# A change to a kernel

A Trainium2 kernel in Tile. Each change is traced through the code before it is run; then its result is given, and at the end why.

## The inputs

From the reference program:

~~~python
D_MODEL = 1024
BATCH = 1
SEQ = 512
DEPTH = 2
N_MIXERS = 2
N_HEADS = 4
QK_DIM = D_MODEL // (2 * N_HEADS)
V_DIM = D_MODEL // N_HEADS
CHUNK = 128
GATE_CAP = 15.0
CONV_WIDTH = 3
D_FF = 4 * D_MODEL
EPS = 1e-6
N_MLSTM_LAYERS = (DEPTH + 1) // 2
N_CONV_LAYERS = DEPTH // 2
QK_COLS = N_HEADS * QK_DIM
MLSTM_IN = 2 * QK_COLS + 2 * D_MODEL + 2 * N_HEADS
CONV_IN = 3 * D_MODEL
DEPTH_2 = 1
GRID_W = 64
CTX_LEN = 256
H_A = 8
KV_A = 2
G_A = H_A // KV_A
DH_A = 64
WINDOW = 128
BLOCK = 128
BAND = BLOCK + 2 * WINDOW
H_B = 8
NOPE_B = 64
ROPE_B = 32
V_B = 64
Q_RANK = 384
KV_RANK = 256
MLA_SCALE = (NOPE_B + ROPE_B) ** -0.5
W_QA = H_A * DH_A
W_KA = KV_A * DH_A
W_VA = KV_A * DH_A
IN_WIDTHS = (W_QA, W_KA, W_VA, Q_RANK, KV_RANK, ROPE_B)
IN_DIM = sum(IN_WIDTHS)
SPLIT_POINTS = tuple(int(v) for v in np.cumsum(IN_WIDTHS)[:-1])
MIX_DIM = H_A * DH_A + H_B * V_B
N_EXPERTS = 16
CAP_FACTOR = 2
D_FF_2 = 512
ROPE_BASE = 10000.0
_drawn_inputs = setup_inputs
def setup_inputs(seed=0):
    out = dict(first_inputs(seed))
    for name, value in second_inputs(seed + 1).items():
        if name != "x":
            out[name + "_2"] = value
    return out
def setup_inputs(seed=0):
    import zlib
    import numpy as np
    out = dict(_drawn_inputs(seed))
    spreads = {}
    factors = {'ctx_2': 7.424,
     'c_ctx_2': 3.073,
     'b_mod_2': 8.0,
     'norm_attn_2': 8.0,
     'norm_ffn_2': 8.0,
     'sink_2': 8.0,
     'q_norm_2': 8.0,
     'kv_norm_2': 8.0,
     'w_q_up_2': 6.826}
    for name, (base, spread) in spreads.items():
        noise = np.random.default_rng([zlib.crc32(name.encode()), seed]).standard_normal(out[name].shape)
        drawn = base * np.exp(spread * noise) if base else spread * noise
        out[name] = __import__('jax').numpy.asarray(drawn.astype(out[name].dtype))
    for name, factor in factors.items():
        out[name] = (out[name] * factor).astype(out[name].dtype)
    return out
~~~

## The kernel

This version passes the check below. Parts that the changes do not touch are left out, as marked.

~~~python
from contextlib import ExitStack
import numpy as np
import concourse.bass as bass
import concourse.tile as tile
from concourse import mybir
from concourse._compat import with_exitstack
F32 = mybir.dt.float32
F32R = mybir.dt.float32r
BF = mybir.dt.bfloat16
I32 = mybir.dt.int32
AF = mybir.ActivationFunctionType
OP = mybir.AluOpType
AX = mybir.AxisListType
PSUM = bass.MemoryType.PSUM
S = 512
D = 1024
KD = D // 128
NH = 4
DFF = 4 * D
EPS = 1e-6
NEG = -1e30
class Net:
    def __init__(self, ctx, tc, a):
        self.ctx, self.tc, self.nc, self.a = ctx, tc, tc.nc, a
        self.cst = ctx.enter_context(tc.tile_pool(name="cst", bufs=1))
        self.smp = ctx.enter_context(tc.tile_pool(name="smp", bufs=1))
# ... lines 27 to 30 left out
    def open_sb(self, name, bufs, side=None):
        g = self.tc.tile_pool(name=name, bufs=2, reuse_waits="tile", side=side)
        self.pools[name] = g
        pool = g.__enter__()
        for tag, n in bufs.items():
            self.tags[tag] = (pool, n)
    def open_ps(self, name, n):
        self.nps = n
        self.psn = name
        self.pools["ps"] = self.tc.tile_pool(name=name, bufs=n, space=PSUM, reuse_waits="tile")
        self.ps = self.pools["ps"].__enter__()
    def close(self, key):
        self.pools.pop(key).__exit__(None, None, None)
    def t(self, shape, dt=F32, tag="t"):
        self.n += 1
        pool, bufs = self.tags[tag]
        return pool.tile(shape, dt, name=f"{tag}{self.n}", tag=tag, bufs=bufs)
    def p(self, shape=(128, 512), dt=F32):
        self.n += 1
        return self.ps.tile(list(shape), dt, name=f"ps{self.n}", tag="ps", bufs=self.nps)
    def p2(self):
        self.n += 1
        return self.ps.tile([128, 1024], F32, name=f"pw{self.n}", tag="pw", bufs=2)
    def c(self, shape, dt=F32, name=None):
        self.n += 1
# ... lines 56 to 62 stand in the diff
            raw = self.t([128, k, n], tag="raw")
            nc.sync.dma_start(raw, src.rearrange("(k p) n -> p k n", p=128))
        out = []
        kk = min(k, 1024 // n)
        for k0 in range(0, k, kk):
            h = self.t([128, kk, n], F32R, tag=tags[0])
            lo = self.t([128, kk, n], F32R, tag=tags[1])
            nc.scalar.copy(h, raw[:, k0:k0 + kk])
            (eng or nc.vector).tensor_sub(lo, raw[:, k0:k0 + kk], h.bitcast(F32))
            out += [(h[:, j], lo[:, j]) for j in range(kk)]
        return out
    def mm3(self, out, st, mv, first, last):
        mm = self.nc.tensor.matmul
        mm(out, st[0], mv[0], start=first, stop=False)
        mm(out, st[0], mv[1], start=False, stop=False)
        mm(out, st[1], mv[0], start=False, stop=last)
    def split(self, src, g, n=S):
        nc = self.nc
        h = self.t([128, n], F32R, tag="op")
        lo = self.t([128, n], F32R, tag="op")
        if g is None:
            nc.scalar.copy(h, src)
            nc.vector.tensor_sub(lo, src, h.bitcast(F32))
        else:
            nc.scalar.activation(h, src, AF.Copy, scale=g)
            nc.vector.scalar_tensor_tensor(lo, src, g, h.bitcast(F32), op0=OP.mult, op1=OP.subtract)
        return h, lo
    def consts(self):
        nc, a = self.nc, self.a
        self.ident = self.c([128, 128], name="ident")
        nc.sync.dma_start(self.ident, a["k_ident"])
        self.identb = self.c([128, 128], BF, name="identb")
        nc.vector.tensor_copy(self.identb, self.ident)
        self.ones = self.c([128, 1], name="ones")
        nc.vector.memset(self.ones, 1.0)
# ... lines 98 to 100 left out
    def vectors(self):
# ... lines 102 to 117 left out
        nc.tensor.transpose(pv[:, 0:64], v1[0:64], self.ident[0:64, 0:64])
        nc.vector.tensor_copy(vc[:, 0:64], pv[:, 0:64])
        def rest():
            pv = self.p()
            nc.tensor.transpose(pv[:, 0:48], v3[0:48], self.ident[0:48, 0:48])
            nc.tensor.transpose(pv[:, 128:197], v2[0:69], self.ident[0:69, 0:69])
# ... lines 124 to 129 left out
    def rstd_cols(self, ms, w, scale):
        v = self.nc.vector
        s, y, q = (self.sm([128, w]) for _ in range(3))
        v.tensor_scalar(s, ms, scale, EPS, op0=OP.mult, op1=OP.add)
        if self.logs:
            self.nc.scalar.activation(y, ms, AF.Ln, scale=scale, bias=self.eps)
            self.nc.scalar.activation(y, y, AF.Exp, scale=-0.5)
            v.tensor_mul(q, y, y)
            v.scalar_tensor_tensor(q, q, -0.5, s, op0=OP.mult, op1=OP.mult)
            v.scalar_tensor_tensor(y, q, 1.5, y, op0=OP.add, op1=OP.mult)
            return y
        b = self.sm([128, w], I32)
        v.tensor_scalar(b, s.bitcast(I32), 1, None, op0=OP.logical_shift_right)
        v.tensor_scalar(y.bitcast(I32), b, -1.0, 1597463007.0, op0=OP.mult, op1=OP.add)
        for _ in range(3):
            v.tensor_mul(q, y, y)
            v.scalar_tensor_tensor(q, q, -0.5, s, op0=OP.mult, op1=OP.mult)
            v.scalar_tensor_tensor(y, q, 1.5, y, op0=OP.add, op1=OP.mult)
        return y
    HALF = (slice(0, 256), slice(256, 512))
    class Sumsq:
        def __init__(self, net, n=8):
# ... lines 152 to 158 stand in the diff
            i = self.cnt[lo]
            for h in range(lo, hi):
                self.cnt[h] += 1
# ... lines 162 to 168 stand in the diff
    def rstd(self, acc, d=D, n=4, copy=True):
        cols, pc = self.colsum(acc, d, n)
        return cols, self.bcast_rows(cols, n, copy, pc if n < 4 else None)
    def colsum(self, acc, d=D, n=4, fold=None):
        nc = self.nc
        pc = self.p()
        for c in range(n):
            nc.tensor.matmul(pc[:, c:c + 1], acc[:, c * 128:(c + 1) * 128], self.ones, start=True, stop=True)
        if fold is None:
            return self.rstd_cols(pc[:, :n], n, 1.0 / d), pc
        f, f2 = fold
        ms = self.sm([128, n])
        nc.vector.tensor_mul(ms, pc[:, :n], f2)
        cols = self.rstd_cols(ms, n, 1.0)
        nc.vector.tensor_mul(cols, cols, f)
        return cols, pc
    def factor(self, cols, power):
        v = self.nc.vector
        f, f2 = cols, self.sm([128, 4])
        if power == 2:
            f = self.sm([128, 4])
            v.tensor_mul(f, cols, cols)
        v.scalar_tensor_tensor(f2, f, 1.0 / D, f, op0=OP.mult, op1=OP.mult)
        return f, f2
    def bcast_rows(self, cols, n, copy=True, pb=None, tag="t"):
# ... lines 194 to 196 left out
        for c in range(n):
            nc.tensor.transpose(pb[:, o + c * 128:o + (c + 1) * 128], cols[:, c:c + 1].to_broadcast([128, 128]), self.ident)
        if not copy:
            return pb[:, o:o + n * 128]
        rb = self.t([128, n * 128], tag=tag)
        nc.scalar.copy(rb, pb[:, o:o + n * 128])
# ... lines 203 to 213 left out
    def start(self, first):
        nc, xt = self.nc, self.xt
        ops = []
        for k in range(KD):
            pt = self.p()
            for c in range(4):
                nc.tensor.transpose(pt[:, c * 128:(c + 1) * 128], xt[c, k // 4][:, (k % 4) * 128:(k % 4) * 128 + 128], self.ident)
            ops.append(self.split(pt, self.g(0, 0, k)))
            (nc.scalar.copy if k % 2 else nc.vector.tensor_copy)(self.x[:, k], pt)
            first(k, ops[k])
        ssq = self.sm([128, 8])
        for c in range(4):
            for h in range(2):
                sq = self.t([128, 512])
                nc.scalar.activation(sq, xt[c, h], AF.Square, accum_out=ssq[:, 2 * c + h:2 * c + h + 1])
        ss = self.sm([128, 4])
        sv = ssq.rearrange("p (c h) -> p c h", h=2)
        nc.vector.tensor_add(ss, sv[:, :, 0], sv[:, :, 1])
        return ops, self.rstd_cols(ss, 4, 1.0 / D)
    class Boundary:
        def __init__(self, net, mm, evac, y, ss, gpost, gnext=None, fold=None, squares=True):
            self.net, self.mm, self.evac, self.y, self.ss, self.gpost, self.gnext = net, mm, evac, y, ss, gpost, gnext
            self.fold = fold
            self.sq = [None] * KD if squares else None
            self.ops = [(net.t([128, S], F32R, tag="op"), net.t([128, S], F32R, tag="op")) for _ in range(KD)] if gnext else None
            self.acc = net.t([128, S], tag="acc") if squares else None
# ... lines 240 to 242 left out
        def colsum(self, hf):
            fold = self.fold and [f[:, 2 * hf:2 * hf + 2] for f in self.fold]
            self.c = self.net.colsum(self.ss.acc[:, self.net.HALF[hf]], n=2, fold=fold)
        def bcast(self):
            self.rb = self.net.bcast_rows(self.c[0], 2, False, self.c[1])
        def residual(self, hf, ks):
            net, nc = self.net, self.net.nc
            sl = net.HALF[hf]
            for k in ks:
                t = net.t([128, 256], tag="th")
                nc.vector.scalar_tensor_tensor(t, self.y[k][:, sl], self.gpost(k), self.rb, op0=OP.mult, op1=OP.mult)
                xk = net.x[:, k, sl]
                if self.ops is None:
                    (nc.vector if k % 2 else nc.gpsimd).tensor_add(xk, xk, t)
                else:
                    nc.vector.tensor_add(xk, xk, t)
                    h, lo = self.ops[k][0][:, sl], self.ops[k][1][:, sl]
                    nc.scalar.activation(h, xk, AF.Copy, scale=self.gnext(k))
# ... lines 261 to 266 left out
        def squares(self, hf, eng=None):
# ... lines 268 to 276 left out
    def boundary(self, mm, evac, y, ss, gpost, gnext, wnext, fold=None, late=False):
# ... lines 278 to 304 left out
        cols, _ = self.colsum(b.acc)
        return b.ops, ps, lambda: cols
    def boundary_out(self, mm, evac, y, ss, gpost, fill, fold):
# ... lines 308 to 325 left out
        ca, _ = self.colsum(b.acc[:, self.HALF[0]], n=2)
# ... lines 327 to 331 left out
    def gemm(self, p, wp, cs, ops, nk=KD, sl=None):
        for k in range(nk):
            o = ops[k] if sl is None else (ops[k][0][:, sl], ops[k][1][:, sl])
            self.mm3(p, (wp[k][0][:, cs], wp[k][1][:, cs]), o, k == 0, k == nk - 1)
    def mlstm(self):
# ... lines 337 to 345 left out
        ops, cols = self.start(first)
# ... lines 347 to 356 left out
        cs = self.cs = self.c([128, 2, KD], name="csilu")
# ... lines 358 to 367 left out
        nc.scalar.activation(z, z, AF.Tanh, scale=1.0 / 15.0, bias=bg15)
# ... lines 369 to 414 left out
        pc = self.p()
# ... lines 416 to 456 left out
        def values(h):
# ... lines 458 to 460 left out
            tokmajor(1024 + h * 256, lambda c, o: nc.scalar.activation(v[c // 2][:, c % 2, 0:256], o, AF.Copy,
                                                                       scale=cols[:, c:c + 1]))
            return v
        def gate_o(h):
            og = [self.t([128, 2, 256], tag="og") for _ in range(2)]
            tokmajor(2048 + h * 256, lambda c, o: nc.scalar.activation(og[c // 2][:, c % 2], o, AF.Sigmoid,
                                                                       scale=cols[:, c:c + 1]))
            return og
        def stage_b(h, P, qi, kw, v):
# ... lines 470 to 473 left out
            for c in range(4):
# ... lines 475 to 490 left out
                sq = self.t([128, 256])
# ... lines 492 to 503 left out
        def stage_c(h, num, comb, og):
            pT = [self.p() for _ in range(2)]
# ... lines 506 to 523 left out
    def out_proj(self, w, ops, gpost, gnext, wnext, fold=None):
        nc = self.nc
        y, ss = [], self.Sumsq(self)
# ... lines 527 to 548 left out
        return self.boundary(mm, evac, y, ss, gpost, gnext, wnext, fold, late=True)
    def mlp(self, l, ops, pu0, gpost, gnext, wnext, filler, fill=None):
# ... lines 551 to 555 left out
        ss = self.Sumsq(self)
        N = (slice(0, 128), slice(128, 256))
        def act(u, src):
            t = self.t([128, S])
            nc.scalar.activation(t, src, AF.Relu)
            sq = self.t([128, S])
            nc.scalar.activation(sq, t, AF.Square)
            h, lo = u
# ... lines 564 to 628 left out
    def conv(self, ops, pc0, cols):
# ... lines 630 to 633 left out
        for j in range(4):
            if j == 0:
                pc = pc0[0:2]
            else:
                wc = self.wpiece(w[:, D + j * 256:D + (j + 1) * 256], KD, 256)
                pc = [self.p() for _ in range(2)]
# ... lines 640 to 649 left out
            pbs = [self.p() for _ in range(2)]
            for hh in range(2):
                self.gemm(pbs[hh], wb, N[hh], ops)
            cx = []
            for hh in range(2):
                t1 = self.t([128, S])
                nc.scalar.copy(t1, pc[hh])
                nc.vector.tensor_mul(t1, t1, px[hh])
                cx.append(t1)
            if j == 0:
                fold = self.factor(cols(), 1)
                c2 = self.sm([128, 4])
                nc.vector.tensor_mul(c2, fold[0], fold[0])
                rb2 = self.bcast_rows(c2, 4, tag="rb")
            for hh in range(2):
# ... lines 665 to 670 left out
                nc.scalar.activation(yv, u[:, 0:S], AF.Copy, scale=self.wconv(0, kk))
                nc.vector.scalar_tensor_tensor(yv, u[:, 1:S + 1], self.wconv(1, kk), yv, op0=OP.mult, op1=OP.add)
                nc.vector.scalar_tensor_tensor(yv, u[:, 2:S + 2], self.wconv(2, kk), yv, op0=OP.mult, op1=OP.add)
# ... lines 674 to 676 left out
    def small_weights(self, src, k, n, pad, tag):
# ... lines 678 to 680 left out
        nc.sync.dma_start(raw[:, :, pad:], src.rearrange("(k p) n -> p k n", p=128))
        h = self.t([128, k, pad + n], F32R, tag=tag)
        lo = self.t([128, k, pad + n], F32R, tag=tag)
        nc.scalar.copy(h, raw)
        nc.vector.tensor_sub(lo, raw, h.bitcast(F32))
        return [(h[:, i], lo[:, i]) for i in range(k)]
    def block1(self):
# ... lines 688 to 691 left out
        self.open_sb("W", {"raw": 3, "wh": 4, "wl": 4}, side="right")
        self.open_sb("Q", {"op": 28, "t": 16, "th": 6, "acc": 2, "rb": 1})
# ... lines 694 to 699 left out
        self.cmask = self.t([128, 512], BF, tag="one1")
# ... lines 701 to 726 left out
        g = lambda l, n: (lambda k: self.g(l, n, k))
        wu, wc = a["w_mlp_up"], a["w_in_conv"][0]
        nx = self.out_proj(a["w_out_mlstm"][0], hops, g(0, 1), g(0, 2), [wu[0][:, 0:256], wu[0][:, 256:512]])
        self.close("P1")
        self.open_sb("P2", {"b4": 4, "u": 4})
        self.open_sb("R2", {"wkr": 2}, side="right")
        filler = self.mods()
        nx = self.mlp(0, *nx[:2], g(0, 3), g(1, 0), [wc[:, D:D + 256], wc[:, 2 * D:2 * D + 256]], filler)
        hops, fold = self.conv(*nx)
        nx = self.out_proj(a["w_out_conv"][0], hops, g(1, 1), g(1, 2), [wu[1][:, 0:256], wu[1][:, 256:512]], fold)
        return self.mlp(1, *nx[:2], g(1, 3), None, [], filler, self.ctx_gemms())
    def mods(self):
        nc, a = self.nc, self.a
# ... lines 740 to 747 stand in the diff
                nc.tensor.matmul(p[32 * i:32 * i + 32, 0:256], ones, a_, start=True, stop=True, tile_position=(0, 32 * i),
                                 skip_group_check=True)
            t = self.t([128, 256])
            nc.scalar.copy(t, p[:, 0:256])
            return t
        def columns(t, j, nv):
            p = self.p()
            for f in range(2):
                nc.tensor.transpose(p[:, f * 128:f * 128 + 128], t[:, f * 128:f * 128 + 128], self.ident)
            col = p[:, 0:256].rearrange("p (f i r) -> p f i r", f=2, i=4)[:, :, :, 0]
            if nv == 2:
                for jj in range(2):
                    nc.vector.tensor_copy(self.mod[:, 2 * j - 2 + 2 * jj:2 * j + 2 * jj], col[:, :, 2 * jj:2 * jj + 2])
            else:
                nc.vector.tensor_copy(self.mod[:, 2 * j - 6:2 * j + 2, 0].rearrange("p (i f) -> p f i", f=2), col)
        sums, t = [], None
        for j in range(24):
# ... lines 765 to 767 left out
            if nv == 2:
                acc = [pair[:, 0], pair[:, 1]]
            else:
                acc = [pair[:, len(sums) % 2]]
            sums += acc
            for hf in range(2):
                raw = self.t([128, 4, 256], tag="b4")
                nc.sync.dma_start(raw, a["w_mod_2"][0][hf * 512:(hf + 1) * 512, j * 256:(j + 1) * 256].rearrange("(k p) n -> p k n", p=128))
                for v in range(nv):
                    for k in range(4):
                        c = cs[:, v, hf * 4 + k:hf * 4 + k + 1]
                        if hf + k == 0:
                            o = nc.vector.tensor_scalar(acc[v], raw[:, k], c, None, op0=OP.mult)
                            if v == 0 and j % 2 == 0:
                                self.tc.keep_in_program_order(o)
                        else:
                            nc.vector.scalar_tensor_tensor(acc[v], raw[:, k], c, acc[v], op0=OP.mult, op1=OP.add)
# ... lines 785 to 793 left out
        nc.vector.tensor_add(self.mod, self.mod, self.vc[:, 128:176][:, :, None].to_broadcast([128, 48, 2]))
        self.A = self.c([128, 8, 3], name="modA")
        na, nf = self.vc[:, 88:96], self.vc[:, 96:104]
        for i, (sc, g) in enumerate(((self.mod[:, 8:16, 0], na), (self.mod[:, 8:16, 1], na), (self.mod[:, 32:40, 0], nf))):
            nc.vector.scalar_tensor_tensor(self.A[:, :, i], sc, 1.0, g, op0=OP.add, op1=OP.mult)
        ssq = self.sm([128, 4])
        cin = a["ctx_2"][0].rearrange("(c p) (h d) -> c h p d", p=128, h=2)
        xt = {}
        for c in range(2):
            for h in range(2):
                xt[c, h] = self.t([128, 512], tag="u")
                nc.sync.dma_start(xt[c, h], cin[c, h])
                sq = self.t([128, 512])
                nc.scalar.activation(sq, xt[c, h], AF.Square, accum_out=ssq[:, 2 * c + h:2 * c + h + 1])
        self.wkr = self.small_weights(a["w_in_2"][0][:, 1408:1440], KD, 32, 64, "wkr")
        ss = self.sm([128, 2])
        sv = ssq.rearrange("p (c h) -> p c h", h=2)
        nc.vector.tensor_add(ss, sv[:, :, 0], sv[:, :, 1])
        cols = self.rstd_cols(ss, 2, 1.0 / D)
# ... lines 813 to 818 left out
        for k2 in range(KD // 2):
            o = self.t([128, 2, 2, 256], F32R, tag="b4")
            pt = self.p()
            for i in range(2):
                k = k2 * 2 + i
                for c in range(2):
                    nc.tensor.transpose(pt[:, i * 256 + c * 128:i * 256 + c * 128 + 128],
                                        xt[c, k // 4][:, (k % 4) * 128:(k % 4) * 128 + 128], self.ident)
                pi = pt[:, i * 256:i * 256 + 256]
                A, sh = self.A[:, k, 1:2], self.mod[:, k, 1:2]
                t = self.t([128, 256], tag="th")
                nc.vector.tensor_scalar(t, pi, A, sh, op0=OP.mult, op1=OP.add)
                nc.scalar.copy(o[:, i, 0], t)
# ... lines 832 to 834 left out
    def lat_ops(self, cols, step):
        nc = self.nc
        rb = self.t([128, S], tag="rb")
        ops = [(self.t([128, S], F32R, tag="op"), self.t([128, S], F32R, tag="op")) for _ in range(KD)]
        pb = self.bcast_rows(cols[0], 2, False)
        for hf in range(2):
            sl = self.HALF[hf]
            nc.scalar.copy(rb[:, sl], pb)
            for k in range(KD):
                t = self.t([128, 256])
                nc.vector.scalar_tensor_tensor(t, self.x[:, k, sl], self.A[:, k, 0:1], rb[:, sl], op0=OP.mult, op1=OP.mult)
                h, lo = ops[k][0][:, sl], ops[k][1][:, sl]
# ... lines 847 to 853 left out
    def rope(self, src, ti, rows=slice(0, 128), add=True):
# ... lines 855 to 866 left out
    def ctx_gemms(self):
# ... lines 868 to 871 left out
        pc, pr, pk = (self.p() for _ in range(3))
# ... lines 873 to 882 left out
    def norm_ops(self, src, d, gcols, width, tag, out):
        nc = self.nc
        acc = None
        for s in src:
            sq = self.t([128, width])
            nc.scalar.activation(sq, s, AF.Square)
            if acc is None:
                acc = sq
# ... lines 891 to 893 left out
        cols, pc = self.colsum(acc, d, width // 128)
        yield
        rb = self.bcast_rows(cols, width // 128, False)
        for i, s in enumerate(src):
# ... lines 898 to 900 left out
            lo = self.t([128, width], F32R, tag=tag)
# ... lines 902 to 918 left out
    def attention_in(self, cols):
# ... lines 920 to 937 left out
        pl = [self.p() for _ in range(4)]
# ... lines 939 to 944 left out
        pc, pr, pk = self.pctx
# ... lines 946 to 1007 left out
    class Unit:
        def __init__(self, net, out, i, kts, values, scores, sink=None):
# ... lines 1010 to 1030 left out
        def norm(self):
# ... lines 1032 to 1035 left out
            ri = net.sm([128, 2])
# ... lines 1037 to 1039 left out
        def turn(self):
# ... lines 1041 to 1045 left out
            for gi, grp in enumerate(groups):
                pt = net.p()
# ... lines 1048 to 1054 left out
        def back(self):
# ... lines 1056 to 1060 left out
            for m, kt in enumerate(self.kts):
                for e in range(2):
                    nc.tensor.matmul(o[e * 64:e * 64 + 64], self.values(kt, e), self.PT[e, m], start=m == 0, stop=m == n - 1,
                                     tile_position=(0, e * 64), skip_group_check=True)
# ... lines 1065 to 1087 left out
    def wsub(self, src, k, hs, es, tags=("ws", "ws", "ws")):
# ... lines 1089 to 1093 left out
        def rest():
            h = self.t([128, k, n], F32R, tag=tags[1])
            lo = self.t([128, k, n], F32R, tag=tags[2])
# ... lines 1097 to 1101 left out
    def attention(self):
# ... lines 1103 to 1105 left out
        scale = 96 ** -0.5
# ... lines 1107 to 1127 left out
        def prep(pair):
            if pair % 2 == 0:
                wr = self.wsub(wq, 3, slice(pair * 2, pair * 2 + 4), rot)
# ... lines 1131 to 1133 left out
            if pair % 2 == 0:
                wr = wr()
# ... lines 1136 to 1142 left out
            self.gemm(pq, wn, slice(0, 128), self.cqn, 3)
            q[pair] = []
            for e in range(2):
# ... lines 1146 to 1149 left out
                nc.scalar.activation(qh[nope], pq[rows], AF.Copy, scale=scale)
                nc.vector.scalar_tensor_tensor(ql[nope], pq[rows], scale, qh[nope].bitcast(F32), op0=OP.mult, op1=OP.subtract)
                qr = self.t([96, S], tag="qr")
                nc.vector.tensor_add(qr[rot], rq[pair][0][Q], rq[pair][1][Q])
                nc.scalar.activation(qh[rot], qr[rot], AF.Copy, scale=scale)
                nc.vector.scalar_tensor_tensor(ql[rot], qr[rot], scale, qh[rot].bitcast(F32), op0=OP.mult, op1=OP.subtract)
# ... lines 1156 to 1158 left out
            self.gemm(pkc[:, 0:256], wkn, slice(0, 128), self.ckn_c, 2)
            self.gemm(pkl, wkn, slice(0, 128), self.ckn, 2)
            for e in range(2):
                rows = slice(e * 64, e * 64 + 64)
                kh, kl = kb[pair % 2][e]
                for src, sl in ((pkc[rows, 0:256], slice(0, 256)), (pkl[rows], slice(256, 768))):
                    nc.scalar.copy(kh[nope, sl], src)
                    nc.vector.tensor_sub(kl[nope, sl], src, kh[nope, sl].bitcast(F32))
# ... lines 1167 to 1204 left out
        def first_out():
            h, lo = (self.t([128, KD, 128], F32R, tag=tag) for tag in ("ha", "la"))
            src = a["w_out_2"][0][:, 0:128].rearrange("(h k p) n -> h p k n", h=2, p=128)
            for i in range(2):
                raw = self.t([128, 4, 128])
                nc.sync.dma_start(raw, src[i])
                sl = slice(4 * i, 4 * i + 4)
                nc.scalar.copy(h[:, sl], raw)
                nc.vector.tensor_sub(lo[:, sl], raw, h[:, sl].bitcast(F32))
            self.wo = [(h[:, i], lo[:, i]) for i in range(KD)]
# ... lines 1215 to 1220 left out
                units[n - 1].norm()
            for f in extra.get(n, ()):
                f()
            if 0 <= n - lag < len(units):
                units[n - lag].turn()
            if n - lag - 1 >= 0:
                units[n - lag - 1].back()
        return [units[4 * j + 3].out["ops"] for j in range(8)]
    def attention_out(self, oops):
        nc, a = self.nc, self.a
        w = a["w_out_2"][0]
        cs = [slice(0, 128)] + [slice(128 + 256 * j, min(384 + 256 * j, D)) for j in range(4)]
        piece = lambda j: self.wpiece(w[:, cs[j]], KD, cs[j].stop - cs[j].start)
        wps = [self.wo, piece(1)]
        wr = self.t([128, KD, 16], tag="wr")
        nc.sync.dma_start(wr, a["w_router_2"][0].rearrange("(k p) e -> p k e", p=128))
        wa = self.t([128, KD, 16], tag="wr")
        nc.gpsimd.tensor_tensor(wa, wr, self.A[:, :, 2][:, :, None].to_broadcast([128, KD, 16]), op=OP.mult)
# ... lines 1239 to 1251 stand in the diff
            self.gemm(p, wps[j], slice(c0, c0 + 128), oops)
            if k == 1:
                pw = self.p()
                for i in range(KD):
                    nc.tensor.matmul(pw[:, 0:16], self.mod[:, 24 + i, 0:1].to_broadcast([128, 128]), wr[:, i],
                                     start=i == 0, stop=i == KD - 1)
# ... lines 1258 to 1290 stand in the diff
        self.mv = self.t([128, 4, 8, 6], F32R, tag="mv")
        nc.gpsimd.tensor_copy(self.mv[:, :, :, 0:2], self.tok[:, S:S + 4][:, :, None, None].to_broadcast([128, 4, 8, 2]))
# ... lines 1293 to 1327 stand in the diff
        self.onehots(0)
        for pr in range(2):
            self.slots(pr)
            self.fetch(pr)
    def onehots(self, q):
        self.oh[q] = [self.t([128, 256], F32R, tag="oh") for _ in range(4)]
        for c in range(4):
            self.nc.vector.tensor_tensor(
                self.oh[q][c].rearrange("p (e s) -> p e s", s=64),
                self.tok[:, 1:65][:, None, :].to_broadcast([128, 4, 64]),
                self.rank[:, c, 4 * q:4 * q + 4][:, :, None].to_broadcast([128, 4, 64]), op=OP.is_equal)
    def slots(self, pr):
# ... lines 1340 to 1350 left out
    def fetch(self, pr):
        self.g[pr] = self.t([128, D], tag="wl")
        self.nc.gpsimd.indirect_dma_start(out=self.g[pr], out_offset=None, in_=self.h2d,
                                          in_offset=bass.IndirectOffsetOnAxis(ap=self.slot[pr][2], axis=0))
    def moe_loads(self):
# ... lines 1356 to 1359 left out
        cols = lambda pr, dh: [v(wd, e)[:, :, dh * 512:dh * 512 + 512] for e in (2 * pr, 2 * pr + 1)]
        for pr in range(8):
            src = rows(wg, 0)
            if pr == 7:
                src += cols(6, 0) + cols(6, 1) + rows(wg, 1) + rows(wu, 0) + rows(wu, 1)
            else:
                src += rows(wg, 1)
                for hf in range(2):
                    src += rows(wu, hf) + (cols(pr - 1, hf) if pr else [])
            for ap in src:
# ... lines 1370 to 1377 left out
    def moe(self, loads, out):
        nc, a = self.nc, self.a
        def feed(pr):
            xs = self.t([128, KD, 128], tag="xs")
            g = self.g.pop(pr)
            for hf in range(2):
                p = self.p()
                for j in range(4):
                    k = hf * 4 + j
                    nc.tensor.transpose(p[:, j * 128:(j + 1) * 128], g[:, k * 128:(k + 1) * 128], self.ident)
                for j in range(4):
                    k = hf * 4 + j
                    A, sh, pk = self.A[:, k, 2:3], self.mod[:, 24 + k, 0:1], p[:, j * 128:(j + 1) * 128]
                    if j % 2:
                        nc.scalar.activation(xs[:, k], pk, AF.Identity, scale=A, bias=sh)
                    else:
                        nc.vector.tensor_scalar(xs[:, k], pk, A, sh, op0=OP.mult, op1=OP.add)
                yield xs
        def scatter(dh, ys, oT):
            for k in range(dh * 4, dh * 4 + 4):
# ... lines 1398 to 1401 left out
                nc.vector.scalar_tensor_tensor(self.x[:, k], p, self.mod[:, 40 + k, 0:1], self.x[:, k], op0=OP.mult, op1=OP.add)
        def third(aT, r, n=512):
            py = self.p()[:, 0:n]
            for f in range(4):
                for e in range(2):
                    nc.tensor.matmul(py[e * 64:e * 64 + 64], aT[:, f, e * 64:e * 64 + 64], r[e][:, f], start=f == 0, stop=f == 3,
                                     tile_position=(0, e * 64))
            return py
        def down(aT, val):
            py = third(aT, [next(loads) for e in range(2)])
            h = self.t([128, 512], F32R, tag="ys")
            lo = self.t([128, 512], F32R, tag="ys")
            nc.scalar.activation(h, py, AF.Copy, scale=val)
            nc.vector.scalar_tensor_tensor(lo, py, val, h.bitcast(F32), op0=OP.mult, op1=OP.subtract)
            return h, lo
# ... lines 1417 to 1420 left out
        def half(p, hf):
            r = [next(loads) for e in range(2)]
            for k in range(hf * 4, hf * 4 + 4):
                for e in range(2):
                    nc.tensor.matmul(p[e * 64:e * 64 + 64], xs[:, k, e * 64:e * 64 + 64], r[e][:, k % 4], start=k == 0, stop=k == 7,
                                     tile_position=(0, e * 64))
        def inner(sg):
            pt = self.p()
            for f in range(4):
                nc.tensor.transpose(pt[:, f * 128:(f + 1) * 128], sg[:, f * 128:(f + 1) * 128], self.ident)
            aT = self.t([128, 4, 128])
# ... lines 1432 to 1436 left out
        for pr in range(8):
# ... lines 1438 to 1441 left out
            if pr:
                aT = inner(sg)
# ... lines 1444 to 1448 left out
            if pr == 7:
                X = [self.p() for _ in range(4)]
                for c in range(4):
                    tokens(X[c], 0, c)
# ... lines 1453 to 1455 left out
            for hf in range(2):
# ... lines 1457 to 1459 left out
                if 0 < pr < 7:
                    ys.append(down(aT, val))
# ... lines 1462 to 1465 left out
            if pr == 6:
                nf, gf = self.t([128, D], tag="wh"), self.t([128, D], tag="wh")
                nc.scalar.dma_start(nf, a["norm_final_2"].partition_broadcast(128))
                for hf in range(2):
                    p = self.p()
                    for j in range(4):
                        nc.tensor.transpose(p[:, j * 128:(j + 1) * 128],
                                            self.mod[:, 40 + 4 * hf + j, 0:1].to_broadcast([128, 128]), self.ident)
                    nc.scalar.copy(gf[:, hf * 512:hf * 512 + 512], p)
            num, val, _ = self.slot[pr]
            oT = self.t([128, S], F32R, tag="aT")
            nc.vector.tensor_scalar(oT, self.tok[:, 0:S], num, None, op0=OP.is_equal)
# ... lines 1478 to 1483 left out
        aT = inner(sg)
        nc.scalar.activation(self.sm([128, 1]), sg[:, 0:1], AF.Sqrt, scale=0.0)
        res = [self.t([128, D], tag=tag) for tag in ("la", "wl", "wl", "wl")]
        ssq = self.sm([128, 16])
        X += [self.p() for _ in range(2)]
        for c in range(2):
            tokens(X[4 + c], 1, c)
        for j in range(4):
            py = third(aT, next(loads).rearrange("p e f n -> e p f n"), 256)
            y = self.t([128, 256])
            nc.vector.scalar_tensor_tensor(y, py, val, gf[:, j * 256:j * 256 + 256], op0=OP.mult, op1=OP.mult)
            h, lo = self.t([128, 256], F32R, tag="ys"), self.t([128, 256], F32R, tag="ys")
            nc.scalar.copy(h, y)
            nc.vector.tensor_sub(lo, y, h.bitcast(F32))
            if j == 2:
                X += [self.p() for _ in range(2)]
                for c in range(2, 4):
                    tokens(X[4 + c], 1, c)
            sl = slice((j % 2) * 256, (j % 2) * 256 + 256)
            for c in range(4):
                Xc = X[j // 2 * 4 + c][:, sl]
                nc.tensor.matmul(Xc, oT[:, c * 128:(c + 1) * 128], h, start=False, stop=False, skip_group_check=True)
                nc.tensor.matmul(Xc, oT[:, c * 128:(c + 1) * 128], lo, start=False, stop=True, skip_group_check=True)
                sq = self.t([128, 256])
                nc.scalar.activation(sq, Xc, AF.Square, accum_out=ssq[:, c * 4 + j:c * 4 + j + 1])
            if j == 1:
                for c in range(4):
                    nc.vector.tensor_mul(res[c][:, 0:512], X[c], nf[:, 0:512])
        ss, cols = self.sm([128, 4]), self.sm([128, 4])
        nc.vector.reduce_sum(ss, ssq.rearrange("p (c j) -> p c j", j=4), axis=AX.X)
        nc.scalar.activation(cols, ss, AF.Sqrt, scale=1.0 / D, bias=self.eps)
        nc.vector.reciprocal(cols, cols)
        o = out[0].rearrange("(c p) d -> c p d", p=128)
        for c in range(4):
            nc.scalar.activation(res[c][:, 0:512], res[c][:, 0:512], AF.Copy, scale=cols[:, c:c + 1])
            nc.vector.scalar_tensor_tensor(res[c][:, 512:1024], X[4 + c], cols[:, c:c + 1], nf[:, 512:1024], op0=OP.mult, op1=OP.mult)
            (nc.sync, nc.scalar)[c % 2].dma_start(o[c], res[c])
    def block2(self, cols, out):
# ... lines 1522 to 1526 left out
        self.close("R2")
        self.close("W")
        self.open_sb("W0", {"ha": 1, "la": 1}, side="right")
        self.open_sb("A1", {"cq": 6, "ws": 5, "qr": 1}, side="right")
        self.open_sb("A2", {"b3b": 4, "vB": 1, "kb": 4}, side="right")
        oops = self.attention()
        self.close("ps")
        self.close("A2")
        self.close("A1")
        self.close("K2")
        self.open_ps("ps3", 8)
        nm, mz = 10, 2
        self.open_sb("W2", {"wh": 3, "wl": 3}, side="right")
# ... lines 1540 to 1546 stand in the diff
        self.open_sb("R1", {"mx": 1})
# ... lines 1548 to 1554 stand in the diff
            yield from pre
            yield from loads
        self.moe(chain(), out)
def host_consts():
    k = {"k_ident": np.eye(128, dtype=np.float32)}
    s, l = np.arange(128)[:, None], np.arange(128)[None, :]
    k["k_cmask"] = np.tile(np.where(s <= l, 0.0, -NEG).astype(np.float32), (1, 4))
    t = np.arange(S, dtype=np.float32)
    k["k_tok"] = np.concatenate([np.tile(t, (128, 1)), t.reshape(4, 128).T], axis=1)
    q, b = np.arange(128)[:, None], np.arange(128)[None, :]
    k["k_wmask"] = np.concatenate([np.where(b >= q, 0.0, NEG), np.zeros((128, 128)), np.where(b <= q, 0.0, NEG)], axis=1).astype(np.float32)
    t = np.arange(S)
    rows, cols = t // 64, t % 64
# ... lines 1568 to 1585 left out
    net = Net(ctx, tc, aps)
# ... lines 1587 to 1589 left out
def kernel(**inputs):
# ... lines 1591 to 1594 left out
    for name, v in [(n, inputs[n]) for n in IN] + list(host_consts().items()):
        v = np.ascontiguousarray(v)
        arrays[f"in_{name}_dram"] = v
        aps[name] = nc.dram_tensor(f"in_{name}_dram", v.shape, mybir.dt.from_np(v.dtype), kind="ExternalInput").ap()
    out = nc.dram_tensor("out_0_dram", (1, S, D), F32, kind="ExternalOutput").ap()
# ... lines 1600 to 1603 left out
~~~

## The check

Each version is built for the chip and then run in the instruction-level simulator with its race detector on. The run must end, and the outputs must be finite and agree with the reference within bounds. A version can fail by a data race, a semaphore race, a deadlock, NaN or inf, wrong values, a read of memory that it has not written, or a refusal by the build. The simulator fills memory that was never written with NaN and refuses most reads of bytes that still belong to an earlier tile. Tile gives a tile its slot at its first write; tiles of one tag take their slots in the order in which the code first writes them, while other ready work may be reordered; a deadlock over slots is found when the kernel is built.

## Change 1, to the kernel above

~~~diff
--- before.py
+++ after.py
@@ -56,7 +56,7 @@
         return self.cst.tile(shape, dt, name=name or f"c{self.n}")
     def sm(self, shape, dt=F32):
         self.n += 1
-        return self.smp.tile(shape, dt, name=f"sm{self.n}", tag=f"sm{shape[-1]}", bufs=16 if shape[-1] <= 2 else 2 if shape[-1] == 64 else 8)
+        return self.smp.tile(shape, dt, name=f"sm{self.n}", tag=f"sm{shape[-1]}", bufs=16 if shape[-1] <= 2 else 3 if shape[-1] == 64 else 8)
     def wpiece(self, src, k, n, tags=("wh", "wl"), eng=None, raw=None):
         nc = self.nc
         if raw is None:
@@ -152,7 +152,7 @@
             self.net, self.n = net, n
             self.acc = net.t([128, S], tag="acc")
             self.cnt = [0, 0]
-        def add(self, src, sl=slice(0, S)):
+        def add(self, src, sl=slice(0, S), tag="th"):
             net, nc = self.net, self.net.nc
             o = self.acc[:, sl]
             lo, hi = sl.start // 256, sl.stop // 256
@@ -162,7 +162,7 @@
             if i == 0:
                 nc.scalar.activation(o, src, AF.Square)
                 return
-            sq = net.t([128, S]) if lo + 2 == hi else net.t([128, 256], tag="th")
+            sq = net.t([128, S]) if lo + 2 == hi else net.t([128, 256], tag=tag)
             nc.scalar.activation(sq, src, AF.Square)
             eng = nc.vector if i >= self.n - 2 or lo + 2 != hi else nc.gpsimd
             eng.tensor_add(o, o, sq)
@@ -740,8 +740,7 @@
         cs = self.cs
         self.mod = self.c([128, 48, 2], name="modc")
         nc.vector.memset(self.mod, 0.0)
-        ones = self.c([128, 32], name="ones32")
-        nc.gpsimd.memset(ones, 1.0)
+        ones = self.ones.to_broadcast([128, 32])
         def rows(acc):
             p = self.p()
             for i, a_ in enumerate(acc):
@@ -1239,13 +1238,16 @@
         pl = self.p()
         shw = self.sm([128, 16])
         ss = self.Sumsq(self)
-        def stats(k):
-            for c in range(4):
-                nc.tensor.matmul(pl[:, c * 16:c * 16 + 16], self.x[:, k, c * 128:c * 128 + 128], wa[:, k], start=k + c == 0,
-                                 stop=k == KD - 1 and c == 3, skip_group_check=True)
-        for k in range(KD):
+        def stats(k, cs=range(4)):
+            for c in cs:
+                nc.tensor.matmul(pl[32 * c:32 * c + 16, 0:128], wa[:, k], self.x[:, k, c * 128:c * 128 + 128], start=k == 0,
+                                 stop=k == KD - 1, tile_position=(0, 32 * c), skip_group_check=True)
+        def update(k, p, sl):
+            xk = self.x[:, k, sl]
+            nc.vector.scalar_tensor_tensor(xk, p, self.mod[:, 16 + k, 0:1], xk, op0=OP.mult, op1=OP.add)
+        for k in range(5):
             j = (k + 1) // 2
-            if k % 2 == 0 and j + 2 < 5:
+            if k % 2 == 0:
                 wps.append(piece(j + 2))
             p = self.p()
             c0 = k * 128 - cs[j].start
@@ -1258,33 +1260,103 @@
                 nc.vector.tensor_copy(shw, pw[:, 0:16])
             if k:
                 stats(k - 1)
-            nc.vector.scalar_tensor_tensor(self.x[:, k], p, self.mod[:, 16 + k, 0:1], self.x[:, k], op0=OP.mult, op1=OP.add)
+            update(k, p, slice(0, S))
             ss.add(self.x[:, k])
-        stats(KD - 1)
-        cols, _ = self.colsum(ss.acc)
-        lg = self.sm([128, 64])
-        for c in range(4):
-            nc.vector.scalar_tensor_tensor(lg[:, c * 16:c * 16 + 16], pl[:, c * 16:c * 16 + 16], cols[:, c:c + 1], shw,
+        self.lg = self.sm([128, 64]).rearrange("p (c e) -> p c e", c=4)
+        self.cols = self.sm([128, 4])
+        self.shw = shw
+        self.pl = pl
+        last = {}
+        for hf in range(2):
+            sl = self.HALF[hf]
+            for k in range(5, KD):
+                j = (k + 1) // 2
+                p = self.p()
+                c0 = k * 128 - cs[j].start
+                self.gemm(p[:, 0:256], wps[j], slice(c0, c0 + 128), oops, sl=sl)
+                if hf == 0:
+                    stats(k - 1, range(4) if k == 5 else (0, 1))
+                elif k == 5:
+                    stats(KD - 1, (0, 1))
+                    self.rstd_half(0, ss.acc, last[0])
+                else:
+                    stats(k - 1, (2, 3))
+                    if k == 6:
+                        self.softmax_half(0, "op")
+                update(k, p[:, 0:256], sl)
+                if k < KD - 1:
+                    ss.add(self.x[:, k, sl], sl, "op")
+                else:
+                    last[hf] = self.t([128, 256], tag="op")
+                    nc.scalar.activation(last[hf], self.x[:, k, sl], AF.Square)
+        self.affinity_half(0, "op")
+        self.h2d = self.tc.dram_tile([S, D], F32, name="h2d")
+        self.stage_half(0, ("ha", "la"))
+        stats(KD - 1, (2, 3))
+        self.rstd_half(1, ss.acc, last[1])
+    def rstd_half(self, hf, acc, last):
+        nc = self.nc
+        pc = self.p()
+        for i in range(2):
+            c = 2 * hf + i
+            nc.tensor.matmul(pc[:, i:i + 1], acc[:, c * 128:(c + 1) * 128], self.ones, start=True, stop=False)
+            nc.tensor.matmul(pc[:, i:i + 1], last[:, i * 128:(i + 1) * 128], self.ones, start=False, stop=True)
+        y = self.rstd_cols(pc[:, 0:2], 2, 1.0 / D)
+        nc.vector.tensor_copy(self.cols[:, 2 * hf:2 * hf + 2], y)
+    def softmax_half(self, hf, tag):
+        nc = self.nc
+        lT = self.t([128, 128], tag=tag)
+        sp = slice(64 * hf, 64 * hf + 64)
+        nc.scalar.copy(lT[sp], self.pl[sp, 0:128])
+        pt = self.p()
+        nc.tensor.transpose(pt[:, 0:64], lT[sp], self.ident[sp, sp])
+        lg = self.lg[:, 2 * hf:2 * hf + 2]
+        for i in range(2):
+            nc.vector.scalar_tensor_tensor(lg[:, i], pt[:, 32 * i:32 * i + 16], self.cols[:, 2 * hf + i:2 * hf + i + 1], self.shw,
                                            op0=OP.mult, op1=OP.add)
-        return cols, lg.rearrange("p (c e) -> p c e", c=4)
-    def route(self, cols, lg):
+        mx = self.sm([128, 2])
+        nc.vector.reduce_max(mx, lg, axis=AX.X)
+        nc.vector.tensor_tensor(lg, lg, mx[:, :, None].to_broadcast([128, 2, 16]), op=OP.subtract)
+        nc.scalar.activation(lg, lg, AF.Exp)
+        sm = self.sm([128, 2])
+        nc.vector.reduce_sum(sm, lg, axis=AX.X)
+        ri = self.sm([128, 2])
+        nc.vector.reciprocal(ri, sm)
+        nc.vector.tensor_tensor(lg, lg, ri[:, :, None].to_broadcast([128, 2, 16]), op=OP.mult)
+    def affinity_half(self, hf, tag):
+        nc = self.nc
+        pT = self.p()
+        for i in range(2):
+            nc.tensor.transpose(pT[0:16, i * 128:(i + 1) * 128], self.lg[:, 2 * hf + i], self.ident)
+        wk = self.t([16, 256], tag=tag)
+        nc.vector.tensor_copy(wk, pT[0:16, 0:256])
+        top = self.top[hf] = self.sm([16, 64])
+        for r in range(8):
+            v = top[:, 8 * r:8 * r + 8]
+            nc.vector.max(v, wk)
+            if r < 7:
+                nw = self.t([16, 256], tag=tag)
+                nc.vector.match_replace(out=nw, in_to_replace=v, in_values=wk, imm_value=-1.0)
+                wk = nw
+    def stage_half(self, hf, tags):
+        nc = self.nc
+        hd = self.h2d.rearrange("(c p) d -> c p d", p=128)
+        for i in range(2):
+            c = 2 * hf + i
+            t = self.t([128, D], tag=tags[i])
+            for h in range(2):
+                p = self.p()
+                for j in range(4):
+                    nc.tensor.transpose(p[:, j * 128:(j + 1) * 128], self.x[:, h * 4 + j, c * 128:(c + 1) * 128], self.ident)
+                nc.scalar.activation(t[:, h * 512:h * 512 + 512], p, AF.Copy, scale=self.cols[:, c:c + 1])
+            nc.scalar.dma_start(hd[c], t)
+    def route(self):
         nc, a = self.nc, self.a
+        lg = self.lg
         self.tok = self.t([128, S + 4], tag="tok")
         nc.scalar.dma_start(self.tok, a["k_tok"])
-        mx = self.sm([128, 4])
-        nc.vector.reduce_max(mx, lg, axis=AX.X)
-        nc.vector.tensor_tensor(lg, lg, mx[:, :, None].to_broadcast([128, 4, 16]), op=OP.subtract)
-        nc.scalar.activation(lg, lg, AF.Exp)
-        sm = self.sm([128, 4])
-        nc.vector.reduce_sum(sm, lg, axis=AX.X)
-        ri = self.sm([128, 4])
-        nc.vector.reciprocal(ri, sm)
-        nc.vector.tensor_tensor(lg, lg, ri[:, :, None].to_broadcast([128, 4, 16]), op=OP.mult)
-        pT = self.p()
-        for c in range(4):
-            nc.tensor.transpose(pT[0:16, c * 128:(c + 1) * 128], lg[:, c], self.ident)
-        aT = self.t([16, S], tag="aT")
-        nc.vector.tensor_copy(aT, pT[0:16])
+        self.softmax_half(1, "t")
+        self.affinity_half(1, "aT")
         tri = self.t([128, 2, 128], BF, tag="tri")
         nc.gpsimd.memset(tri[:, 1], 1.0)
         nc.vector.tensor_scalar(tri[:, 0], self.tok[:, 0:128], self.tok[:, S:S + 1], None, op0=OP.is_ge)
@@ -1293,35 +1365,29 @@
         l4 = lg.rearrange("p c (q e) -> p c q e", e=2)
         nc.gpsimd.tensor_copy(self.mv[:, :, :, 2:6:2], l4)
         nc.gpsimd.tensor_sub(self.mv[:, :, :, 3:6:2], l4, self.mv[:, :, :, 2:6:2].bitcast(F32))
-        self.h2d = self.tc.dram_tile([S, D], F32, name="h2d")
-        hd = self.h2d.rearrange("(c p) d -> c p d", p=128)
-        for c in range(4):
-            t = self.t([128, D], tag="wh" if c else "ha")
-            for hf in range(2):
-                p = self.p()
-                for j in range(4):
-                    nc.tensor.transpose(p[:, j * 128:(j + 1) * 128], self.x[:, hf * 4 + j, c * 128:(c + 1) * 128], self.ident)
-                nc.scalar.activation(t[:, hf * 512:hf * 512 + 512], p, AF.Copy, scale=cols[:, c:c + 1])
-            nc.scalar.dma_start(hd[c], t)
-        wk = aT
-        for r in range(8):
-            v = self.sm([16, 8])
-            nc.vector.max(v, wk)
-            nw = self.t([16, S], tag="aT")
-            nc.vector.match_replace(out=nw, in_to_replace=v, in_values=wk, imm_value=-1.0)
-            wk = nw
+        self.stage_half(1, ("wh", "wh"))
+        m = self.top[0]
+        nc.vector.tensor_tensor(m, m, self.top[1][:, ::-1], op=OP.max)
+        th = self.sm([16, 1])
+        nc.vector.tensor_reduce(th, m, axis=AX.X, op=OP.min)
         pT = self.p()
-        for c in range(4):
-            nc.tensor.transpose(pT[:, c * 16:c * 16 + 16], wk[:, c * 128:(c + 1) * 128], self.ident[0:16, 0:16])
-        sel = self.t([128, 4, 16], BF, tag="sel")
-        nc.vector.tensor_scalar(sel, pT[:, 0:64].rearrange("p (c e) -> p c e", c=4), 0.0, None, op0=OP.is_lt)
-        pp = self.p()[:, 0:64].rearrange("p (c e) -> p c e", c=4)
+        nc.tensor.transpose(pT[:, 0:16], th.to_broadcast([16, 128]), self.ident[0:16, 0:16])
+        sel = self.t([128, 4, 2, 16], BF, tag="sel")
+        T = pT[:, 0:16][:, None, :].to_broadcast([128, 4, 16])
+        nc.vector.tensor_tensor(sel[:, :, 0], lg, T, op=OP.is_gt)
+        nc.vector.tensor_tensor(sel[:, :, 1], lg, T, op=OP.is_equal)
+        pp = self.p()[:, 0:128].rearrange("p (c s e) -> p c s e", c=4, s=2)
         nc.tensor.matmul(pp, tri[:, 0], sel, start=True, stop=False, skip_group_check=True)
         for c in range(3):
-            nc.tensor.matmul(pp[:, c + 1:], tri[:, 1], sel[:, c:c + 1].to_broadcast([128, 3 - c, 16]), start=False, stop=c == 2,
+            nc.tensor.matmul(pp[:, c + 1:], tri[:, 1], sel[:, c:c + 1].to_broadcast([128, 3 - c, 2, 16]), start=False, stop=False,
                              skip_group_check=True)
+        for c in range(4):
+            nc.tensor.matmul(pp[:, :, 1], tri[:, 1], sel[:, c:c + 1, 0].to_broadcast([128, 4, 16]), start=False, stop=c == 3,
+                             skip_group_check=True)
+        both = self.t([128, 4, 2, 16])
+        nc.vector.tensor_mul(both, pp, sel)
         rank = self.t([128, 4, 16], tag="rank")
-        nc.vector.tensor_mul(rank, pp, sel)
+        nc.vector.tensor_add(rank, both[:, :, 0], both[:, :, 1])
         self.rank = rank
         self.oh, self.slot, self.g = {}, {}, {}
         self.slots_all = self.c([128, 8, 8], name="slots")
@@ -1540,7 +1606,8 @@
         self.open_sb("W3", {"raw": 2}, side="right")
         self.open_sb("M", {"mw": nm}, side="right")
         self.open_sb("K3", {"t": 2, "acc": 1, "wr": 2})
-        logits = self.attention_out(oops)
+        self.top = {}
+        self.attention_out(oops)
         self.close("K3")
         self.close("K1")
         self.open_sb("R0", {"t": 4, "aT": 2, "sel": 1, "tri": 1, "rank": 1, "mv": 1, "tok": 1, "mz": mz, "oh": 8, "xs": 2})
@@ -1548,7 +1615,7 @@
         self.mwtags = ["mw"] * 7 + ["mx"] + ["mw"] * (nm - 7) + ["raw"] * 2 + ["mz"] * mz + (["mw"] * nm + ["raw"] * 2 + ["mz"] * mz) * 10
         loads = self.moe_loads()
         pre = [next(loads) for _ in range(nm + 3 + mz)]
-        self.route(*logits)
+        self.route()
         self.close("R1")
         self.open_sb("R3", {"ys": 4})
         def chain():
~~~

### Trace

1. Hunks in order.
- `sm`: tag `sm64` goes from 2 to 3 slots.
- `Sumsq.add`: new `tag` argument for the half-width square tile.
- `mods`: `ones` becomes a broadcast of `self.ones`, the stationary operand in `rows`.
- `stats`: operands swapped, output `pl[32c:32c+16, 0:128]`, column tile `32*c`; the full-width loop runs k=0..4.
- New half-width loop k=5..7, `rstd_half`, `softmax_half`, `affinity_half`, `stage_half`; tags `ps`, `op`, `ha`, `la`, `sm2`, `sm4`, `sm64`; DRAM `h2d`.
- `route`: second half, threshold `th`, `sel` [128,4,2,16], `pp` 128 columns, `both`, `rank`.
- `block2`: `self.top`, `route()` without arguments.

2. `ones`. `consts` writes `nc.vector.memset(self.ones, 1.0)` long before `mods`. The operand is [128,32] fp32 with step 0. A step-0 stationary operand is already accepted at `self.mod[:, 24 + i, 0:1].to_broadcast([128, 128])`. The removed GpSimd memset guarded only the removed tile.

3. Weight pieces. k=0,2,4 give j=0,1,2 and append pieces 2,3,4. For k=5,6,7: j=3,3,4; `cs[3]`=640:896, `cs[4]`=896:1024; c0=0,128,0, all in range. In `wpiece`, n=256 gives kk=4 and two `wh` tiles; piece 4 has n=128, kk=8, one tile. Pieces 3 and 4 are now read in both halves: 2+1=3 live tiles against `"wh": 3, "wl": 3`. Piece 2 is released after gemm k=4, which needs nothing later, so piece 4 gets its slot.

4. `stats` coverage. c=0,1: k=0..3 in the first loop, k=4,5,6 at hf=0, k=7 at hf=1,k=5. c=2,3: k=4 at hf=0,k=5; k=5,6 at hf=1,k=6,7; k=7 after the loop. Each call follows `update` of that k and half. Can four `start=True` in one bank erase each other? The Trainium skill, PSUM — Partial Sum Buffer, states that the first matmul clears bits only on the quadrants it writes, and groups in different quadrants are independent. Each c owns quadrant c.

5. `ss.acc`. Five full adds set both counts to 5; k=5,6 add per half with lo+2≠hi, on VectorE; k=7 goes to `last[hf]`, summed by the second matmul in `rstd_half`. There PE program order is start/stop for column 0, then for column 1: the second start clears bits of a finished column, data stay. `self.cols[:, 0:2]` is written before `softmax_half(0)` and `stage_half(0)` read it; columns 2:4 before `route`.

6. The read of `pl`. `nc.scalar.copy(lT[sp], self.pl[sp, 0:128])` reads 64 partitions. The matmuls write `pl[32 * c:32 * c + 16, 0:128]`: for hf=0 partitions 0..15 and 32..47. Who writes 16..31 and 48..63? `pl = self.p()` is fresh and `stats` is its only printed writer; the lines around it stand in the diff. The PSUM page cited in step 4 says that in a written quadrant the inactive partitions keep their data untouched. The old `stats` wrote all 128 partitions of the 64 columns that were read. Now 32 partitions × 128 columns read by this copy were never written under `pl`. The pool `ps3` occupies banks that earlier pools used; those bytes are an earlier tile's, or never written.

7. Would the junk be harmless numerically? `transpose(pt[:, 0:64], lT[sp], ...)` sends rows 16..31 and 48..63 to columns 16..31 and 48..63; only `pt[:, 32 * i:32 * i + 16]` is read. If the transpose is evaluated as a move, junk stays in unused columns; if as a product with the identity, NaN spreads. Either way the copy comes first, and the check counts such a read as a failure. It happens at hf=1,k=6, while groups c=2,3 are open in other quadrants; Tile orders same-bank accesses of two engines within `pl`, so no race arises. The same read recurs for partitions 80..95 and 112..127 in `softmax_half(1, "t")`.

8. PSUM slots, 8 banks. `pl` now lives until `softmax_half(1)` in `route`; `ps3` is opened before `attention_out` and not closed in the printed lines, so the handle is valid. The other seven rotate among `p`, `pw`, `pc`, `pt`, `pT`. Each is released by an ACT or DVE read that depends only on earlier writes. No cycle is formed.

9. Tag `op`. New fp32 tiles: squares, `last`, `lT`, `wk`, `nw`, at most [128,256], within the [128,512] slot. `last[0]` lives one trip; `wk`/`nw` need two slots. Q has `"op": 28`; if `oops` sits there it holds 16 tiles. Whether Q is still open or `op` is rebound is in lines left out. `match_replace` writes a new tile while reading the old: with `"aT": 2`, the eight tiles of `affinity_half(1)` alternate, each freed by the next round.

10. Tags `ha`, `la`, one slot each. `stage_half(0)` takes [128,1024] fp32, 4 KiB, equal to `[128, KD, 128]` F32R. `self.wo` is last read by gemm k=0, so both are free. The prefetches in `pre` and later `res[0]` on `la` follow the DMA that releases the tile. `stage_half(1)` uses `wh` after the last gemm.

11. `sm64`: `lg`, `top[0]`, `top[1]` are live together until `tensor_tensor(m, m, self.top[1][:, ::-1])`; three tiles, three slots. Lines of `slots` are left out. `sm2`: `rstd_cols` takes 3 or 4, softmax 3, of 16. `h2d` chunks 0,1 and 2,3 are all written before `fetch`.

12. New operands. The negative step is on a DVE SBUF input; the Trainium skill, VectorE: DVE Perf Modes, names step ±1 as a condition of its 2×_1P mode, for 16-bit dtypes. Both inputs start at partition 0. `is_gt` has one PSUM input `T`, one SBUF. Transposes with `ident[sp, sp]` start at the partition of `lT[sp]`, 0 or 64. `th.to_broadcast([16, 128])` transposes to [128,16]. `pp` spans 128 fp32 in one bank; the first matmul writes all of it with start, so later strided ones add. The matmul patterns have three free dims; the Trainium skill does not say a limit for them beyond the 4-D layout.

13. Selection. With both lists descending, the elementwise max against the reversed list gives the top 64 of the union, its minimum is the 64th value. Greater tokens get ranks 1..G by prefix; equal tokens get G plus their prefix; `onehots` matches `tok[:, 1:65]`, so ranks above 64 drop. Ties go to the lowest index. The transposed threshold must equal `lg` bit for bit after two PE transposes, which write the input uncast.

14. Weighing. Slots, accumulation flags and the ranking close. The finding of step 6 holds on every schedule: the ScalarE copy reads partitions of `pl` that no instruction wrote. A build refusal of a new operand would come earlier but is only possible, with no printed line showing it. NaN spreading through the transpose would come later than the read. The forecast is a refused read of unwritten or stale PSUM at `softmax_half(0, "op")`.

Verdict before the run: it reads memory that it has not written, or goes out of bounds (chance of passing: 25 in 100).

### Result

The version read memory that it had not written, or went out of bounds.

~~~text
RuntimeError: Attempt to read data for psum tensor ps2469_13286 (id: 575) accessed memory that's potentially conflicting with
  - pw2433_13107 (line 53, id: 563)
~~~

## Trying a fix

Step 6 found this fault. In the message, `ps2469` is likely `pl`, read by the copy in `softmax_half`; `pw2433`, from line 53 in `p2`, is the earlier tile whose bytes remain there. The repair tried here copies written rows only and gives the transpose defined filler.

~~~diff
--- before.py
+++ after.py
@@ -1308,5 +1308,8 @@
         lT = self.t([128, 128], tag=tag)
         sp = slice(64 * hf, 64 * hf + 64)
-        nc.scalar.copy(lT[sp], self.pl[sp, 0:128])
+        nc.vector.memset(lT[sp], 0.0)
+        for i in range(2):
+            rows = slice(64 * hf + 32 * i, 64 * hf + 32 * i + 16)
+            nc.scalar.copy(lT[rows], self.pl[rows, 0:128])
         pt = self.p()
         nc.tensor.transpose(pt[:, 0:64], lT[sp], self.ident[sp, sp])
~~~

Both calls now read only the 16 rows per quadrant that `stats` wrote, and the transpose sees zeros in the 32 filler rows, so no NaN can spread. Slices start at 0, 32, 64 and 96; no tile or slot is added, and Tile orders memset, copies and transpose. The remaining risk is a second fault hidden behind this read, such as the reversed operand, the exact threshold comparison or a left-out user of `sm64` or `op`. Chance of passing: 77 in 100.

The patched version passed the check.

The run confirms the cause and the reading of rows 0, 32, 64 and 96 onward in the simulator; the patched version was not run on a chip. The patch cures the fault: the copies read only written rows, and the filler is zero. It gives up no part of the change; each call has two copies in place of one, plus a memset. Zeroing `pl` before the first `stats` would be another place, but it was not tried. The reading of `ps2469` as `pl`, marked likely, fits the pass.

## Why change 1 failed

The deciding rule is the check's: it refuses most reads of bytes that still belong to an earlier tile, such as this copy's, whatever later becomes of the values. The Trainium skill, PSUM — Partial Sum Buffer, agrees that inactive partitions of a written quadrant keep their old data. Before the change these reads were safe because `stats` wrote all 128 partitions of the 64 columns that were read. Harm on a chip is not settled: only `pt[:, 32 * i:32 * i + 16]` is used, and whether non-finite stale rows would spread through a PE transpose was not run.

The trace in hindsight. The forecast was right, and step 6 decided it. The message settles that step's doubt, "an earlier tile's, or never written": an earlier tile's.

Step 12 is false in "The matmul patterns have three free dims": `pp[:, :, 1]` has two, 4 × 16. Step 10 is wrong to tie the prefetches in `pre` to `ha` and `la`: the printed `self.mwtags` holds only `mw`, `mx`, `raw` and `mz`; of these and `res[0]`, only `res[0]` takes `la`.

Steps 9 and 11 rested on left-out lines (the binding of `op`, lines of `slots`). The build accepted the operands of steps 2 and 12 and found no slot deadlock. The pass of the patched version agrees with steps 4, 5 and 13, in the simulator only. The NaN doubt of step 7 stays open, since the patched version puts zeros in the filler rows.

To carry over. When a change alters which part of a PSUM tile the matmuls write, as swapped operands do here, compare the partitions and columns of every later read of that tile with those written before it under the same tile.
